# A change to a kernel

A Trainium2 kernel in raw Bass. Each change is traced through the code before it is run; then its result is given, and at the end why.

## The inputs

From the reference program:

~~~python
D_MODEL = 1024
BATCH = 1
SEQ = 256
DEPTH = 1
HEAD_DIM = 64
ATT_WIDTH = D_MODEL // 2
RWKV_WIDTH = D_MODEL - ATT_WIDTH
ATT_HEADS = ATT_WIDTH // HEAD_DIM
RWKV_HEADS = RWKV_WIDTH // HEAD_DIM
MIX_WIDTH = ATT_WIDTH + RWKV_WIDTH
DILATED_PATTERNS = ((128, 1), (512, 4), (2048, 16))
DECAY_LORA = 64
AAA_LORA = 64
GATE_LORA = 128
SHIFT_WIDTH = 3 * RWKV_WIDTH + DECAY_LORA + AAA_LORA + GATE_LORA
IN_WIDTH = 3 * ATT_WIDTH + SHIFT_WIDTH
PEER_N_KEYS = 128
PEER_N_EXPERTS = PEER_N_KEYS * PEER_N_KEYS
PEER_HEADS = 8
PEER_KEY_DIM = 256
PEER_TOPK = 16
PEER_TOKEN_BLOCK = 128
NORM_EPS = 1e-6
LNX_EPS = 64e-5
MASK_VALUE = -1e30
DEPTH_2 = 2
ROPE_THETA = 10000.0
GM_HEADS = D_MODEL // 2 // HEAD_DIM
GM_CHUNK = 128
NSA_HEADS = D_MODEL // 2 // HEAD_DIM
NSA_KV = NSA_HEADS // 4
NSA_HPG = NSA_HEADS // NSA_KV
CMP_LEN = 32
CMP_STRIDE = 16
SEL_BLOCK = 64
SEL_TOPN = 8
WINDOW = 512
Q_BLOCK = 128
POOL_WIDTH = D_MODEL // 2
POOL_WINDOWS = (2, 4, 8, 16)
S5_GROUP_CH = 16
def setup_inputs(seed=0):
    out = dict(first_inputs(seed))
    for name, value in second_inputs(seed + 1).items():
        if name != "x":
            out[name + "_2"] = value
    return out
def setup_inputs(seed=0):
    import zlib
    import numpy as np
    out = dict(_drawn_inputs(seed))
    spreads = {}
    factors = {'norm1_g': 2.911,
     'q_norm_g': 8.0,
     'k_norm_g': 8.0,
     'w_decay_up': 5.082,
     'k_k': 3.239,
     'lnx_g': 5.521,
     'lnx_b': 31.437,
     'norm2_g': 7.29}
    for name, (base, spread) in spreads.items():
        noise = np.random.default_rng([zlib.crc32(name.encode()), seed]).standard_normal(out[name].shape)
        drawn = base * np.exp(spread * noise) if base else spread * noise
        out[name] = __import__('jax').numpy.asarray(drawn.astype(out[name].dtype))
    for name, factor in factors.items():
        out[name] = (out[name] * factor).astype(out[name].dtype)
    return out
~~~

## The kernel

This version passes the check below. Parts that the changes do not touch are left out, as marked.

~~~python
from contextlib import ExitStack, contextmanager
import numpy as np
import concourse.bass as bass
from concourse import mybir
F32 = mybir.dt.float32
F32R = mybir.dt.float32r
U32 = mybir.dt.uint32
ACT = mybir.ActivationFunctionType
ALU = mybir.AluOpType
AXX = mybir.AxisListType.X
P = 128
S = 256
# ... lines 13 to 68 left out
        after = (j > i) if d == 0 else (j < i)
# ... lines 70 to 92 left out
def build(nc, A):
    with ExitStack() as ctx:
# ... lines 95 to 217 left out
        def mean_square(pe, squared, summed):
            for k in range(KT):
                pe.wait_ge(squared, k + 1)
                last = nc.tensor.matmul(ps[:, 7, 0:S], mat("ones"), sq[:, k, :], start=(k == 0), stop=(k == KT - 1))
            last.then_inc(summed, 1)
        def take_rstd(dve, summed, scaled, root, inverted):
            dve.wait_ge(summed, 1)
            nc.vector.tensor_scalar(rstd[:, :], ps[:, 7, 0:S], 1.0 / D, NORM_EPS, ALU.mult, ALU.add).then_inc(scaled, 1)
            dve.wait_ge(root, 1)
            nc.vector.reciprocal(rstd[:, :], rstd[:, :]).then_inc(inverted, 1)
            dve.wait_ge(inverted, 1)
        cs = sb("cs", [P, KT])
        with ExitStack() as tmp, stage() as (block, (c_ready, columns, v, squared, summed, scaled, root, inverted, vecs_in,
                                                     x_in, mats_in, *_)):
            acc = sb("acc", [P, T_ADA // KT, D], where=tmp)
            first = take(T_ADA)
            @block.sync
            def _(sp):
                for i in range(RING):
                    sp.dma_start(ring[:, i, :], A["stream"][i]).then_inc(loaded[i], 16)
                sp.dma_start(xT[:, :, :], A["xT"].rearrange("(k p) t -> p k t", p=P)).then_inc(x_in, 16)
                refill(sp, first, T_ADA)
            @block.scalar
            def _(act):
                act.dma_start(vecs[:, :], A["vecs"]).then_inc(vecs_in, 16)
                act.dma_start(mats[:, :, :], A["mats"].rearrange("m p n -> p m n")).then_inc(mats_in, 16)
                act.wait_ge(vecs_in, 16)
                nc.scalar.activation(cs[:, :], vec_all("c"), ACT.Silu).then_inc(c_ready, 1)
                act.wait_ge(x_in, 16)
                for k in range(KT):
                    nc.scalar.activation(sq[:, k, :], xT[:, k, :], ACT.Square).then_inc(squared, 1)
                act.wait_ge(scaled, 1)
                nc.scalar.activation(rstd[:, :], rstd[:, :], ACT.Sqrt).then_inc(root, 1)
                for n in range(AHEAD):
                    high(act, T_ADA + n)
            @block.vector
            def _(dve):
                dve.wait_ge(c_ready, 1)
                for i in range(T_ADA):
                    total, k, slot = acc[:, i // KT, :], i % KT, i % RING
                    if i == T_ADA - 3:
                        dve.wait_ge(summed, 1)
                        nc.vector.tensor_scalar(rstd[:, :], ps[:, 7, 0:S], 1.0 / D, NORM_EPS, ALU.mult, ALU.add
                                                ).then_inc(scaled, 1)
                    dve.wait_ge(loaded[slot], 16 * (i // RING + 1))
                    if k == 0:
                        nc.vector.tensor_scalar(total, ring[:, slot, :], cs[:, 0:1], None, ALU.mult
                                                ).then_inc(tiles_freed, 1)
                    else:
                        dve.wait_ge(tiles_freed, i)
                        nc.vector.scalar_tensor_tensor(total, ring[:, slot, :], cs[:, k:k + 1], total, ALU.mult,
                                                       ALU.add).then_inc(tiles_freed, 1)
                dve.wait_ge(root, 1)
                nc.vector.reciprocal(rstd[:, :], rstd[:, :]).then_inc(inverted, 1)
                low(dve, T_ADA)
                dve.wait_ge(columns, 1)
                nc.vector.tensor_tensor(mod[:, 0:T_ADA], ps[:, 0, 0:T_ADA], vec_all("ada_b")[:, 0:T_ADA], ALU.add
                                        ).then_inc(v, 1)
                dve.wait_ge(v, 1)
                nc.vector.scalar_tensor_tensor(gs[:, 0, :], mod[:, 8:16], 1.0, vec_all("norm1_g"), ALU.add, ALU.mult)
                low(dve, T_ADA + 1)
            @block.tensor
            def _(pe):
                def column(u):
                    pe.wait_ge(tiles_freed, KT * (u + 1))
                    for j in range(KT):
                        last = nc.tensor.matmul(ps[:, 0, u * KT + j:u * KT + j + 1], acc[:, u, j * P:(j + 1) * P],
                                                mat("ones")[:, 0:1], start=True, stop=True)
                    return last
                pe.wait_ge(mats_in, 16)
                mean_square(pe, squared, summed)
                column(0)
                column(1).then_inc(columns, 1)
        late_in = [sem(f"late_in{i}") for i in range(LATE_RING)]
        late_scaled, late_used, late_first = sem("late_scaled"), sem("late_used"), sem("late_first")
        late = ExitStack()
        def late_load(sp, i):
            if i >= LATE_RING:
                sp.wait_ge(late_used, i - LATE_RING + 1)
            sp.dma_start(late_ring[:, i % LATE_RING, :], A["ada_late"][i]).then_inc(late_in[i % LATE_RING], 16)
# ... lines 298 to 315 stand in the diff
            for j in range(KT):
                last = nc.tensor.matmul(ps[:, 7, u * KT + j:u * KT + j + 1], late_acc[:, u, j * P:(j + 1) * P],
                                        mat("ones")[:, 0:1], start=True, stop=True)
            return last
        def project(count, src, evacuate, tok_count=0, tok_evacuate=None, gain=None, copies=False, norm=None, keep=False,
                    stats=False, late_count=0):
            with ExitStack() as tmp, stage() as (block, (bank_free, src_high, src_low, squared, summed, scaled, root,
                                                         inverted, low_copied, normed, shifting, written, *_)):
                first = take(tok_count + count)
                low_part = sb(f"low_part{first}", [P, 2, S], where=tmp)
                whole = None if copies else sb(f"whole{first}", [P, 2, S], where=tmp)
                total = tok_count + count
                splits = min(total, TOTAL - AHEAD - first)
                def bank(i):
                    return i - tok_count + tok_count // 2
                @block.sync
                def _(sp):
                    if late_count:
                        for i in range(total):
                            refill(sp, first + i, 1)
                            if i < late_count:
                                late_load(sp, i)
                    else:
                        refill(sp, first, total)
                if late_count:
                    @block.gpsimd
                    def _(pool):
                        for i in range(late_count):
                            late_add(pool, i)
                @block.scalar
                def _(act):
                    if norm:
                        for k in range(KT):
                            act.wait_ge(normed, k + 1)
                            if keep:
                                nc.scalar.activation(srch[:, k, :], src[:, k, :], ACT.Copy).then_inc(src_high, 1)
                            else:
                                nc.scalar.activation(srch[:, k, :], src[:, k, :], ACT.Identity, bias=norm[1](k)
                                                     ).then_inc(src_high, 1)
                    else:
                        split_high(act, src, gain, src_high)
                    if gain:
                        for k in range(KT):
                            nc.scalar.activation(sq[:, k, :], src[:, k, :], ACT.Square).then_inc(squared, 1)
                        high(act, first + AHEAD)
                        act.wait_ge(scaled, 1)
                        nc.scalar.activation(rstd[:, :], rstd[:, :], ACT.Sqrt).then_inc(root, 1)
                    elif not tok_count:
                        high(act, first + AHEAD)
                    def square(k):
                        act.wait_ge(written, k + 1)
                        nc.scalar.activation(sq[:, k, :], xT[:, k, :], ACT.Square).then_inc(squared, 1)
                    def copy_low(i, turns=0):
                        act.wait_ge(tiles_used, turns * RING + (split_no(first + i) + 1))
                        b = bank(i) % 2
                        nc.scalar.activation(low_part[:, b, :], ps[:, b, S:2 * S], ACT.Copy).then_inc(low_copied, 1)
                    for i in range(tok_count):
                        high(act, first + AHEAD + i)
                        if i < late_count:
                            late_scale(act, i)
                    begin = tok_count
                    if not tok_count:
                        copy_low(0)
                        begin = 1
                    turns = 0 if late_count else (splits - begin) // RING
                    if turns >= 2:
                        with act.Fori(0, turns) as g:
                            for u in range(RING):
                                high(act, first + AHEAD + begin + u, g)
                                copy_low(begin + u, g)
                    else:
                        turns = 0
                    for i in range(begin + turns * RING, total):
                        if i < splits:
                            high(act, first + AHEAD + i)
                        copy_low(i)
                        if i < late_count:
                            late_scale(act, i)
                        if stats and i >= 2:
                            square(i - 2)
# ... lines 396 to 2136 left out
~~~

## The check

Each version is built for the chip and then run in the instruction-level simulator with its race detector on. The run must end, and the outputs must be finite and agree with the reference within bounds. A version can fail by a data race, a semaphore race, a deadlock, NaN or inf, wrong values, a read of memory that it has not written, or a refusal by the build. The simulator fills memory that was never written with NaN and refuses most reads of bytes that still belong to an earlier tile. The race detector takes semaphore waits and drains, with what follows from them, as order. Queue order serves between TensorE's matmuls and transposes, except in the row-tile case below; on another engine it does not order a compute instruction's write after an earlier compute instruction's read, whatever the distance. It also counts as data races, when nothing orders them, two engines on one PSUM bank and 32-partition quadrant, reads included; two matmuls from different row tiles of one tiling mode into one bank and quadrant; and two Pool instructions in which different Q7 cores both read or both write the same 16 partitions, the cores being counted from each operand's start partition. A wait on an engine's compute instruction covers its earlier compute instructions. Most reads of SBUF or PSUM bytes last written under another tensor's name are refused, padding included.

## Change 1, to the kernel above

~~~diff
--- before.py
+++ after.py
@@ -298,18 +298,17 @@
         def late_scale(act, i):
             k, slot = i % KT, i % LATE_RING
             act.wait_ge(late_in[slot], 16 * (i // LATE_RING + 1))
-            if k == 0 and i:
-                act.wait_ge(late_used, i)
             dst = late_ring[:, slot, :] if k else late_acc[:, i // KT, :]
             nc.scalar.activation(dst, late_ring[:, slot, :], ACT.Copy, scale=cs[:, k:k + 1]).then_inc(late_scaled, 1)
         def late_add(pool, i):
             k, slot = i % KT, i % LATE_RING
             total = late_acc[:, i // KT, :]
             pool.wait_ge(late_scaled, i + 1)
+            if i:
+                pool.wait_ge(late_used, i)
             if k == 0:
                 pool.sem_inc(late_used, 1)
             else:
-                pool.wait_ge(late_used, i)
                 nc.gpsimd.tensor_tensor(total, total, late_ring[:, slot, :], ALU.add).then_inc(late_used, 1)
         def late_column(pe, u):
             pe.wait_ge(late_used, KT * (u + 1))
~~~

### Trace

1. The diff in order.
 - Hunk line 1, in `late_scale`: removes `if k == 0 and i: act.wait_ge(late_used, i)`, an Activation wait ahead of the write to `late_acc[:, i // KT, :]`.
 - Hunk line 2, in `late_add`: adds `if i: pool.wait_ge(late_used, i)` after the `late_scaled` wait, now on both branches.
 - Hunk line 3, in `late_add`: drops the same wait from the `else` branch.
 - No shape, index, operand or allocation changes; the semaphore touched is `late_used`.

2. Pool trips by hand, with KT = 1024/128 = 8.
 - i = 0: k = 0; wait `late_scaled` >= 1, no own wait, `pool.sem_inc(late_used, 1)` gives 1.
 - i = 1: wait `late_scaled` >= 2 and `late_used` >= 1, then the add, whose completion gives 2.
 - i = 7: wait `late_used` >= 7; the add gives 8.
 - i = 8: k = 0; wait `late_scaled` >= 9, then `late_used` >= 8, then the increment gives 9.
 - For k != 0 the old and new sequences are the same, since i is then at least 1.

3. Can the bare `sem_inc` at i = 8 overtake the add of i = 7? The Trainium skill's PSUM page warns that a sequencer-only increment can fire while earlier engine work is in flight. Before the change the guard was indirect: Activation waited for `late_used` >= 8 before scaling tile 8, and Pool waited for that scaling. Now Pool itself waits for 8. Only eight earlier increments exist, the last attached to the add of i = 7, so 8 means that add has completed. For this increment, the new wait replaces the order that the removed one gave.

4. Does the removed wait leave the Activation write at i = 8 open to a collision? It writes `late_acc[:, 1, :]`, while Pool may still be adding into `late_acc[:, 0, :]`. The slices are distinct, because the index is `i // KT` without a modulus. The size of `late_acc` is left out, but the indices do not change. The first Pool access to slice 1 is at i = 9, after `late_scaled` >= 10, which covers the write at i = 8. No pair is left unordered there.

5. Does Activation, now running further ahead, touch a ring slot too early? Tile i lands in slot `i % LATE_RING`, and Activation waits for `late_in[slot]` >= `16 * (i // LATE_RING + 1)`. The load of tile i waits for `late_used` >= i - LATE_RING + 1, which means the previous tenant, tile i - LATE_RING, has been handled.
 - If that tenant had k != 0, its count is attached to the add that read the slot, which itself followed the in-place scaling.
 - If it had k = 0, Activation read the slot into `late_acc`, and the `sem_inc` follows Pool's wait on `late_scaled` for that activation.
 Since increments are now serial by Pool's own waits, no later increment can stand in for an earlier one. Running ahead is bounded by the ring.

6. Semaphore conditions. `late_scaled` has one incrementing engine, whose queue the skill describes as strict FIFO, and consecutive activations without a wait on `late_used` already occur inside each group of eight. For `late_used`, each new increment follows a wait for all earlier ones. On `late_in[slot]`, a second DMA increment comes only after Activation's use of the first, through `late_scaled`, Pool, `late_used` and the load's wait. Each closes with an order chain.

7. Could Pool waiting on its own semaphore stall? At i it needs i, and its earlier trips supply exactly i. In `late_scale` Activation now waits only for loads, which depend on `late_used` of older tiles. One dependency edge has gone from Activation, and the edge on Pool points backwards to completed trips: no cycle. At the last trip, i = late_count - 1, the total becomes late_count, as before.

8. Readers after the loop: `late_column` waits for `late_used` >= `KT * (u + 1)`. For u = 0 that is 8, the add of i = 7. For u = 1 it is 16, the add of i = 15. The increment at i = 8 cannot arrive before the add of i = 7, so the first threshold keeps its meaning. Any later Activation use that relied on the removed wait lies in lines left out; the printed ones show none.

9. Weighing: no operand, space or value changes. The riskiest new access is Activation's early write of `late_acc[:, 1, :]` at i = 8 together with Pool's bare increment; distinct slices close the first, and `pool.wait_ge(late_used, i)` before `sem_inc` closes the second. The forecast is a pass.

Verdict before the run: it passes the check (chance of passing: 94 in 100).

### Result

The version passed the check. It also gave the right result on a Trainium2 chip.

## Why change 1 passed

A near version failed with a semaphore race:

~~~text
SemaphoreRace: Pool (I-391) increments semaphore 199:late_used from 8 to 9 and is not ordered after SP (I-314)'s wait for it >= 8, which can be met by Pool (I-389) (incremented it to 8) and also by this update: on hardware the wait may pass after either.
~~~

From that version to this one:

~~~diff
--- before.py
+++ after.py
@@ -305,8 +305,9 @@
             total = late_acc[:, i // KT, :]
             pool.wait_ge(late_scaled, i + 1)
+            if i:
+                pool.wait_ge(late_used, i)
             if k == 0:
                 pool.sem_inc(late_used, 1)
             else:
-                pool.wait_ge(late_used, i)
                 nc.gpsimd.tensor_tensor(total, total, late_ring[:, slot, :], ALU.add).then_inc(late_used, 1)
         def late_column(pe, u):
~~~

The delicate place is tile 8, where k is 0 and Pool raises `late_used` with a bare `pool.sem_inc(late_used, 1)` instead of on an add. The old wait in `late_scale` held Activation until `late_used` was 8, so tile 8's `late_scaled` could not let Pool through early. That wait is gone. Now `pool.wait_ge(late_used, i)` stands ahead of both branches: Pool waits for 8, which only the add of tile 7 completes, before the increment to 9.

The near version waited only in the `else` branch. Its message names Pool I-391, which raises `late_used` from 8 to 9 and so is the bare increment of tile 8, and I-389, which raised it to 8 and so is the add of tile 7. SP's wait for at least 8 could be met by either, so it could pass before that add finished and SP could reload the slot.

The deciding rule comes from the message: an increment that could meet another engine's wait in place of an earlier one must be ordered. The repair does not place the increment to 9 after SP's wait itself; it places it after the increment to 8 that already meets that wait, and the check accepts this. The PSUM skill page gives the chip's reason: a sequencer instruction's increment can fire while earlier engine work is in flight. Activation's early write to `late_acc[:, 1, :]` is harmless because `i // KT` selects another slice.

The trace in hindsight. The forecast was right. Step 3 decided it: it asked whether the bare increment of tile 8 could overtake the add of tile 7 and closed that with Pool's new wait for 8. The near version's run shows that same pair failing without the wait. Steps 4 and 5 closed the extra freedom given to Activation, and the passing run reports no race there. The recount holds: eight increments before tile 8, waits of 9 and 10 on `late_scaled` for tiles 8 and 9, thresholds 8 and 16 for `late_column`. The remark in step 8 about readers elsewhere rested on left-out lines; the simulator run and the right result on the chip agree with it.

To carry over. When a wait is moved off another engine, check each bare semaphore increment that it indirectly held back, and find the wait or explicit drain on the issuing engine that now keeps that increment behind the earlier engine instruction's own increment, or the wait that keeps it behind the other engine's wait which that one meets.
